# A change to a kernel

A Trainium2 kernel in Tile. Each change is traced through the code before it is run; then its result is given, and at the end why.

## The inputs

From the reference program:

~~~python
D_MODEL = 1024
BATCH = 1
SEQ = 512
DEPTH = 2
N_MIXERS = 2
PLE_DIM = 256
ATT_HEADS = 16
ATT_HEAD_DIM = 64
ATT_WIDTH = ATT_HEADS * ATT_HEAD_DIM
QUERY_BLOCK = 128
REC_HEADS = 8
REC_KEY_DIM = 128
REC_VAL_DIM = 128
REC_WIDTH = REC_HEADS * REC_KEY_DIM
REC_VWIDTH = REC_HEADS * REC_VAL_DIM
CHUNK = 64
N_ATT_LAYERS = (DEPTH + 1) // 2
N_REC_LAYERS = DEPTH // 2
EPS = 1e-6
kernel_name = "fox_hgrn2_interleaved_hybrid"
_drawn_inputs = setup_inputs
def setup_inputs(seed: int = 0) -> dict:
    key = jax.random.key(seed)
    ks = jax.random.split(key, 14)
    nrm = jax.random.normal
    D = D_MODEL
    return {
        "x": nrm(ks[0], (BATCH, SEQ, D), jnp.float32),
        "p": nrm(ks[1], (DEPTH, BATCH, SEQ, PLE_DIM), jnp.float32),
        "norm_pre": 1.0 + 0.05 * nrm(ks[2], (DEPTH, D), jnp.float32),
        "norm_post": 1.0 + 0.05 * nrm(ks[3], (DEPTH, D), jnp.float32),
        "att_w_in": nrm(ks[4], (N_ATT_LAYERS, D, 4 * ATT_WIDTH + ATT_HEADS), jnp.float32) * D ** -0.5,
        "att_b_f": jax.random.uniform(ks[5], (N_ATT_LAYERS, ATT_HEADS), jnp.float32, 1.0, 6.0),
        "att_w_out": nrm(ks[6], (N_ATT_LAYERS, ATT_WIDTH, D), jnp.float32) * ATT_WIDTH ** -0.5,
        "rec_w_in": nrm(ks[7], (N_REC_LAYERS, D, 2 * REC_WIDTH + 2 * REC_VWIDTH), jnp.float32) * D ** -0.5,
        "rec_lb": 1.0 + 0.1 * nrm(ks[8], (DEPTH, REC_WIDTH), jnp.float32),
        "rec_out_norm": 1.0 + 0.05 * nrm(ks[9], (N_REC_LAYERS, REC_VAL_DIM), jnp.float32),
        "rec_w_out": nrm(ks[10], (N_REC_LAYERS, REC_VWIDTH, D), jnp.float32) * REC_VWIDTH ** -0.5,
        "ple_w_proj": nrm(ks[11], (DEPTH, PLE_DIM, D), jnp.float32) * PLE_DIM ** -0.5,
        "ple_w_gate": nrm(ks[12], (DEPTH, D, D), jnp.float32) * D ** -0.5,
    }
def setup_inputs(seed=0):
    import zlib
    import numpy as np
    out = dict(_drawn_inputs(seed))
    spreads = {}
    factors = {}
    for name, (base, spread) in spreads.items():
        noise = np.random.default_rng([zlib.crc32(name.encode()), seed]).standard_normal(out[name].shape)
        drawn = base * np.exp(spread * noise) if base else spread * noise
        out[name] = __import__('jax').numpy.asarray(drawn.astype(out[name].dtype))
    for name, factor in factors.items():
        out[name] = (out[name] * factor).astype(out[name].dtype)
    return out
~~~

## The kernel

This version passes the check below. Parts that the changes do not touch are left out, as marked.

~~~python
from contextlib import ExitStack, nullcontext
from functools import partial
from itertools import islice
import concourse.bass as bass
import concourse.tile as tile
from concourse import mybir
from concourse.masks import make_identity, make_causal_mask
from concourse._compat import with_exitstack
F32 = mybir.dt.float32
F32R = mybir.dt.float32r
BF16 = mybir.dt.bfloat16
U8 = mybir.dt.uint8
AF = mybir.ActivationFunctionType
ALU = mybir.AluOpType
AX = mybir.AxisListType.X
PE, DVE = mybir.EngineType.PE, mybir.EngineType.DVE
PSUM = bass.MemoryType.PSUM
P = 128
S = 512
D = 1024
KT = D // P
NT = S // P
EPS = 1e-6
NEG = -1e30
LB_MIN = 0.34
NWAKE = 9
LEAD = 6
REC = [(4, 4, 8)] * 6 + [(4, 4, 5), (3, 3, 9)]
FILL_END = (2, 2, 2, 0, 2, 0, 2, 0, 2, 3, 1, 1, 0, 0)
EARLY, LATE = (0, 1, 2), (3, 4, 5, 6, 7)
C_NPRE = (0, 8)
C_NPOST = (16, 24)
C_LB0, C_LB1 = 32, 40
C_OG = 48
C_BF = 49
NVEC = 50
@with_exitstack
def tile_fox_hgrn2(
    ctx: ExitStack,
    tc: tile.TileContext,
    xT: bass.AP,
    pT: bass.AP,
    vec: bass.AP,
    wfl: bass.AP,
    wA0: bass.AP,
    wB0: bass.AP,
    wA1: bass.AP,
    wB1: bass.AP,
    wo: bass.AP,
    wgC: bass.AP,
    wgA: bass.AP,
    wpl: bass.AP,
    out: bass.AP,
):
    nc = tc.nc
    ve, ac, gp, pe = nc.vector, nc.scalar, nc.gpsimd, nc.tensor
    const = ctx.enter_context(tc.tile_pool(name="const", bufs=1))
    big = ctx.enter_context(tc.tile_pool(name="big", bufs=1))
    wp = ctx.enter_context(tc.tile_pool(name="wp", bufs=3))
    tmp = ctx.enter_context(tc.tile_pool(name="tmp", bufs=2))
    small = ctx.enter_context(tc.tile_pool(name="small", bufs=4))
    ps = ctx.enter_context(tc.tile_pool(name="ps", bufs=4, space=PSUM))
    def psA():
        return ps.tile([P, S], F32, name="psA", tag="A", bufs=2)
    def psB():
        return ps.tile([P, S], F32, name="psB", tag="B", bufs=6)
    vecs = const.tile([P, NVEC], F32, name="vecs")
    nc.sync.dma_start(vecs, vec)
    idle = const.tile([P, S], BF16, name="idle")
    ve.memset(idle, 0.0)
    seed = const.tile([P, 1], F32, name="seed")
# ... lines 72 to 74 left out
    for _ in range(NWAKE):
        pe.matmul(out=wake, lhsT=idle[:, 0:P], rhs=idle, start=True, stop=True)
    ident = const.tile([P, P], F32, name="ident")
    make_identity(nc, ident)
    cmask = const.tile([P, S], BF16, name="cmask")
    gp.memset(cmask, 0.0)
    make_causal_mask(nc, cmask[:, S - P:S], -NEG)
    ones1 = const.tile([P, 1], F32, name="ones1")
    gp.memset(ones1, 1.0)
    mhalf = const.tile([P, NT], F32, name="mhalf")
    gp.memset(mhalf, -0.5)
    def col(c):
        return vecs[:, c:c + 1]
    def first(on=True):
        return tc.high_priority() if on else nullcontext()
    def fetch(ap):
        raw = wp.tile([P, D], F32, name="w_raw", tag="w_raw")
        nc.sync.dma_start(raw, ap)
        return raw
    def load_w(ap, dst=None, raw=None, eng=ve):
        if raw is None:
            raw = fetch(ap)
        if dst is None:
            dst = (wp.tile([P, D], F32R, name="w_hi", tag="w_hi", bufs=2),
                   wp.tile([P, D], F32R, name="w_lo", tag="w_lo", bufs=2))
        hi, lo = dst
        if isinstance(hi, list):
            for i in range(2):
                split(hi[i], lo[i], raw[:, i * S:(i + 1) * S], eng)
        else:
            split(hi, lo, raw, eng)
        return hi, lo
    def kcols(w, k):
        if isinstance(w, list):
            return w[k // 4][:, k % 4 * P:(k % 4 + 1) * P]
        return w[:, k * P:(k + 1) * P]
    def three(out_ps, sta, mov, start, stop):
        pe.matmul(out=out_ps, lhsT=sta[0], rhs=mov[0], start=start, stop=False)
        pe.matmul(out=out_ps, lhsT=sta[1], rhs=mov[0], start=False, stop=False)
        pe.matmul(out=out_ps, lhsT=sta[0], rhs=mov[1], start=False, stop=stop)
    def steps(o, w, src, done):
        for k in range(KT):
            three(o, (kcols(w[0], k), kcols(w[1], k)), (src[0][k], src[1][k]), k == 0, k == KT - 1)
            if k == KT - 1:
                done(o)
            yield
    def lin_a(w, src, alloc=psA):
        o = alloc()
        for _ in steps(o, w, src, lambda o: None):
            pass
        return o
    class Fill:
        def __init__(self):
            self.gens = []
        def add(self, *gens):
            self.gens.extend(gens)
        def run(self, n=1000):
            while n and self.gens:
                try:
                    next(self.gens[0])
                    n -= 1
                except StopIteration:
                    self.gens.pop(0)
    def lin_c(ws, src):
        banks = [psA(), psA(), psB(), psB()]
        for k in range(KT):
            (hi, lo), j = ws[k // 2], k % 2
            cs = [slice(j * S + o * P, j * S + (o + 1) * P) for o in range(4)]
            for b, c in zip(banks, cs):
                pe.matmul(out=b, lhsT=hi[:, c], rhs=src[0][k], start=k == 0, stop=False)
                pe.matmul(out=b, lhsT=lo[:, c], rhs=src[0][k], start=False, stop=False)
            for b, c in zip(banks, cs):
                pe.matmul(out=b, lhsT=hi[:, c], rhs=src[1][k], start=False, stop=k == KT - 1)
        return banks
    def lin_b_tok(chunks, src, half, ready=(), between=None, at=0):
        banks = [psA(), psA(), psB(), psB()] if half % 2 == 0 else [psB() for _ in range(4)]
        for kp in range(4):
            w = ready[kp] if kp < len(ready) else None
            if not isinstance(w, tuple):
                w = load_w(chunks[kp], raw=w)
            for j in range(2):
                k = 2 * kp + j
                f = slice(j * 512, (j + 1) * 512)
                for t in range(NT):
                    c = slice(t * P, (t + 1) * P)
                    three(banks[t], (src[0][k][:, c], src[1][k][:, c]), (w[0][:, f], w[1][:, f]), k == 0, k == KT - 1)
            if between and kp == at:
# ... lines 162 to 164 left out
    def t2(name, dt=F32):
        turn[0] = (turn[0] + 1) % turn[1]
        return tmp.tile([P, S], dt, name=name, tag=f"t2{turn[0]}", bufs=1)
    class Stat:
        def __init__(self):
            self.acc = tmp.tile([P, S], F32, name="ss_acc", tag="ss_acc", bufs=1)
            self.n = 0
            self.rest = self.part = None
        def add(self, src, last=False):
            if self.n == 0:
                ac.activation(out=self.acc, in_=src, func=AF.Square)
            else:
                sq = t2("sq")
                with first(last):
                    ac.activation(out=sq, in_=src, func=AF.Square)
                if last:
                    self.part = sq
                else:
                    ve.tensor_tensor(out=self.acc, in0=self.acc, in1=sq, op=ALU.add)
            self.n += 1
        def mean(self, src, rest):
            ss = psB()
            for t in range(NT):
                pe.matmul(out=ss[:, t:t + 1], lhsT=src[:, t * P:(t + 1) * P], rhs=ones1, start=True, stop=True)
            ms = small.tile([P, NT], F32, name="ms", tag="ms")
            if rest is None:
                ve.tensor_scalar(out=ms, in0=ss[:, 0:NT], scalar1=1.0 / D, scalar2=EPS, op0=ALU.mult, op1=ALU.add)
            else:
                ve.scalar_tensor_tensor(out=ms, in0=ss[:, 0:NT], scalar=1.0 / D, in1=rest, op0=ALU.mult, op1=ALU.add)
            return ms
        def most(self):
            self.rest = self.mean(self.acc, None)
        def rstd(self):
            ms = self.mean(self.part or self.acc, self.rest)
            r = small.tile([P, NT], F32, name="rs", tag="rs")
            gp.tensor_tensor(out=r, in0=ms, in1=mhalf, op=ALU.pow)
            return r
    def spread(r, copy=True):
        rb = psB()
        for t in range(NT):
            pe.matmul(out=rb[:, t * P:(t + 1) * P], lhsT=r[:, t:t + 1].broadcast_to([P, P]), rhs=ident, start=True, stop=True)
        if not copy:
            return rb
        rs = tmp.tile([P, S], F32, name="rbc", tag="rbc", bufs=1)
        ac.copy(rs, rb)
        return rs
    def slots(tag, dt=F32R, ks=range(KT)):
        return [big.tile([P, S], dt, name=f"{tag}{k}", tag=f"{tag}{k}") for k in ks]
    def pair_big(tag):
        return slots(tag + "h"), slots(tag + "l")
    def split(dst_hi, dst_lo, src, eng=ve):
        ins = ac.copy(dst_hi, src)
        eng.tensor_tensor(out=dst_lo, in0=src, in1=dst_hi.bitcast(F32), op=ALU.subtract)
        return ins
    def split_scaled(dst_hi, dst_lo, src, s):
        if isinstance(s, float):
            ins = ac.mul(dst_hi, src, s)
        else:
            ins = ac.activation(out=dst_hi, in_=src, func=AF.Copy, scale=s)
        ve.scalar_tensor_tensor(out=dst_lo, in0=src, scalar=s, in1=dst_hi.bitcast(F32), op0=ALU.mult, op1=ALU.subtract)
        return ins.ins
    def scaled_norm(dst, k, src, gcol, rb):
        un = t2("un")
        ve.scalar_tensor_tensor(out=un, in0=src, scalar=col(gcol + k), in1=rb, op0=ALU.mult, op1=ALU.mult)
        split(dst[0][k], dst[1][k], un)
    class Ahead:
        def __init__(self, layer, y, ple):
            self.st = self.zg = None
            self.layer, self.y, self.ple = layer, y, ple
            self.begun = []
        def load(self, o, dst=None, eng=ve):
            self.begun.append(self.out(o, load_w(wo[self.layer, o], dst, eng=eng)))
        def room(self, mem):
            self.mem = mem
        def load1(self):
            self.load(1, (self.mem[0][0:2], self.mem[1][0:2]), gp if self.layer == 0 else ve)
        def load_emb(self, part):
            raw = fetch((pT[self.layer], wpl[self.layer, 0], wpl[self.layer, 1])[part])
            for k in range(2):
                b = 2 + 2 * part + k
                split(self.mem[0][b], self.mem[1][b], raw[:, k * S:(k + 1) * S], gp if self.layer == 0 else ve)
        def embed(self, o, done):
            hi, lo = self.mem
            b = psB()
            c = slice(o % 4 * P, (o % 4 + 1) * P)
            for k in range(2):
                w = 4 + o // 4 * 2 + k
                three(b, (hi[w][:, c], lo[w][:, c]), (hi[2 + k], lo[2 + k]), k == 0, k == 1)
                if k == 1:
                    done(b)
                yield
        def early(self, o):
            yield from self.embed(o, lambda b: ac.copy(self.ple(o), b))
        def out(self, o, w=None):
            w = w or load_w(wo[self.layer, o])
            yield from steps(psB() if o in (2, 3) else psA(), w, self.y, lambda b: self.evac(o, b))
        def evac(self, o, b):
            self.st.add(b, last=o == KT - 1)
            with first(o == KT - 1):
                ac.activation(out=self.zg[o], in_=b, func=AF.Copy, scale=col(C_NPOST[self.layer] + o))
    def layer_tail(layer, h, ah, zg, last=False):
        st = ah.st = Stat()
        ah.zg, hm = zg, ah.mem
        for g in ah.begun:
            for _ in g:
                pass
        for o in range(len(ah.begun), KT - 1):
            eng = gp if not last and o == len(ah.begun) else ve
            for _ in ah.out(o, load_w(wo[layer, o], eng=eng)):
                pass
        eb = []
        fill = Fill()
        fill.add(*[ah.embed(o, eb.append) for o in LATE])
        with tc.manual_schedule(engines={PE}):
            for _ in ah.out(KT - 1):
                pass
            st.most()
            fill.run(2)
            with first():
                rs = st.rstd()
            fill.run(4)
            with first():
                rb = spread(rs, copy=False)
            fill.run()
        ws = [load_w(wgC[layer, c]) for c in range(2)]
        raws = [fetch(wgC[layer, c]) for c in range(2, 4)]
        def low(k):
            ve.tensor_tensor(out=hm[1][k], in0=h[k], in1=hm[0][k].bitcast(F32), op=ALU.subtract)
        with tc.manual_schedule(engines={DVE}):
            for k in range(KT):
                with first():
                    t = t2("zn")
                    ve.tensor_tensor(out=t, in0=rb, in1=zg[k], op=ALU.mult)
                    ve.tensor_tensor(out=h[k], in0=h[k], in1=t, op=ALU.add)
                    ac.copy(hm[0][k], h[k])
                    if k:
                        low(k - 1)
                if k in (4, 6):
                    ws.append(load_w(None, raw=raws[k // 2 - 2]))
            with first():
                low(KT - 1)
        for o, b in zip(LATE, eb):
            ac.copy(ah.ple(o), b)
        def gated(o, b, f=slice(0, S)):
            sg = t2("sgm")[:, f]
            ac.activation(out=sg, in_=b[:, f], func=AF.Sigmoid)
            ve.tensor_tensor(out=sg, in0=sg, in1=ah.ple(o)[:, f], op=ALU.mult)
            ve.tensor_tensor(out=h[o][:, f], in0=h[o][:, f], in1=sg, op=ALU.add)
            if last:
                nc.sync.dma_start(out[o][:, f], h[o][:, f])
            else:
                nxt(o)
        if not last:
            xg = pair_big("b2")
            stn = Stat()
            def nxt(o):
                split_scaled(xg[0][o], xg[1][o], h[o], col(C_NPRE[1] + o))
                stn.add(h[o])
        banks = lin_c(ws, hm)
        ws = [load_w(wgA[layer, o]) for o in range(2)]
        for o, b in enumerate(banks):
            gated(o, b)
        for o in range(4, KT):
            w = ws.pop(0)
            if last and o == KT - 1:
                for i in range(2):
                    f = slice(i * S // 2, (i + 1) * S // 2)
                    b = psA()
                    for k in range(KT):
                        three(b[:, f], (kcols(w[0], k), kcols(w[1], k)), (hm[0][k][:, f], hm[1][k][:, f]), k == 0, k == KT - 1)
                    gated(o, b, f)
            else:
                b = lin_a(w, hm)
                if o + 2 < KT:
                    ws.append(load_w(wgA[layer, o - 2]))
                gated(o, b)
        return None if last else (xg, stn)
    h = slots("h", F32)
    xg = pair_big("b2")
    st = Stat()
    w_raw = wp.tile([P, D], F32, name="w_raw", tag="w_raw")
    w_first = (wp.tile([P, D], F32R, name="w_hi", tag="w_hi", bufs=2),
               wp.tile([P, D], F32R, name="w_lo", tag="w_lo", bufs=2))
    ready = [w_first]
    made_x = []
    for k in range(KT):
        if k < 2:
            f = slice(k * S, (k + 1) * S)
            nc.sync.dma_start(w_raw[:, f], wB0[0][:, f])
        nc.sync.dma_start(h[k], xT[:, k, :])
        made_x.append(split_scaled(xg[0][k], xg[1][k], h[k], col(C_NPRE[0] + k)))
        if k < 2:
            ve.tensor_copy(w_first[0][:, f], w_raw[:, f])
            ve.tensor_tensor(out=w_first[1][:, f], in0=w_raw[:, f], in1=w_first[0][:, f].bitcast(F32), op=ALU.subtract)
        if k in (3, 5):
            ready.append(fetch(wB0[k // 2]))
    v = [s.rearrange("p (h two d) -> p h two d", two=2, d=64) for s in slots("b3h") + slots("b3l")]
    def evac_v(half, banks):
        for t in range(NT):
            bv = banks[t].rearrange("p (h d) -> p h d", d=64)
            for q in range(2):
                d = v[4 * t + 2 * half + q]
                split_scaled(d[:, :, 0, :], d[:, :, 1, :], bv[:, 4 * q:4 * q + 4, :], r0[:, t:t + 1])
    def squares():
        with tc.issue_after(made_x[3]):
            for k in range(KT):
                st.add(h[k])
    banks = lin_b_tok(wB0[0:4], xg, 0, ready, squares, 2)
    r0 = st.rstd()
    rb = []
    banks1 = lin_b_tok(wB0[4:8], xg, 1, between=lambda: rb.append(spread(r0)))
    evac_v(0, banks)
    u = pair_big("b1")
    for k in range(KT):
        scaled_norm(u, k, h[k], C_NPRE[0], rb[0])
    evac_v(1, banks1)
    att = ctx.enter_context(ExitStack())
    ap_ = att.enter_context(tc.tile_pool(name="att", bufs=2))
    wf = ap_.tile([P, KT, 16], F32, name="wf", tag="wf", bufs=1)
    nc.sync.dma_start(wf, wfl)
    wfs = ap_.tile([P, KT, P], F32R, name="wfs", tag="PTh")
    ve.memset(wfs.bitcast(F32), 0.0)
    split(wfs[:, :, 0:16], wfs[:, :, 32:48], wf)
    fb = psA()
    for k in range(KT):
# ... lines 390 to 395 left out
    ve.tensor_tensor(out=z, in0=fb[0:nh, :], in1=z, op=ALU.add)
    za = t2("fla")[0:nh, :]
    ve.scalar_tensor_tensor(out=za, in0=z, scalar=-1.0, in1=z, op0=ALU.mult, op1=ALU.max)
    expz = ac.activation(out=za, in_=za, func=AF.Exp, scale=-1.0)
    def vrow(c):
        return vecs[:, c:c + 8]
    with tc.issue_after(expz.ins):
        lbt = const.tile([P, 8], F32, name="lbt")
        oml = const.tile([P, 8], F32, name="oml")
        e0 = const.tile([P, 8], F32, name="e0")
        e1 = const.tile([P, 8], F32, name="e1")
        mx = const.tile([P, 8], F32, name="mx")
        ve.tensor_tensor(out=mx, in0=vrow(C_LB0), in1=vrow(C_LB1), op=ALU.max)
        ve.tensor_tensor(out=e0, in0=vrow(C_LB0), in1=mx, op=ALU.subtract)
        ve.tensor_tensor(out=e1, in0=vrow(C_LB1), in1=mx, op=ALU.subtract)
        ac.activation(out=e0, in_=e0, func=AF.Exp)
        ac.activation(out=e1, in_=e1, func=AF.Exp)
        ve.tensor_tensor(out=mx, in0=e0, in1=e1, op=ALU.add)
        ve.reciprocal(out=mx, in_=mx)
        ve.tensor_tensor(out=e0, in0=e0, in1=mx, op=ALU.mult)
        ve.tensor_tensor(out=e1, in0=e1, in1=mx, op=ALU.mult)
        ve.tensor_tensor(out=e1, in0=e0, in1=e1, op=ALU.add)
        ve.tensor_tensor(out=lbt, in0=e1, in1=e0, op=ALU.subtract)
        ve.tensor_scalar(out=oml, in0=lbt, scalar1=-1.0, scalar2=1.0, op0=ALU.mult, op1=ALU.add)
    ac.activation(out=za, in_=za, func=AF.Ln, bias=1.0)
    ve.scalar_tensor_tensor(out=z, in0=z, scalar=0.0, in1=za, op0=ALU.min, op1=ALU.subtract)
# ... lines 422 to 424 left out
    ve.tensor_tensor_scan(out=ccum, data0=onesr, data1=z, initial=0.0, op0=ALU.mult, op1=ALU.add)
    ch = ap_.tile([P, S], F32R, name="ch", tag="qh", bufs=1)[0:nh, :]
    cl = ap_.tile([P, S], F32R, name="cl", tag="ql", bufs=1)[0:nh, :]
    split(ch, cl, ccum)
    cc = ap_.tile([2 * nh, S], F32R, name="cc", bufs=1)
    nc.sync.dma_start(cc[0:2 * nh:2, :].bitcast(F32), ch.bitcast(F32))
# ... lines 431 to 433 left out
    def out_gate(o):
        ac.activation(out=gs[o], in_=lin_a(wg[o] if o < 2 else load_w(wA0[16 + o]), u), func=AF.Silu)
    for o in range(KT - 1):
        out_gate(o)
    turn[:] = 0, 2
    one_f = t2("one_f")
    gp.memset(one_f, 0.0)
    gp.memset(one_f[0:2, :], 1.0)
    qB, kB = [], []
    for b in range(2):
        if b == 0:
            qB.append([ap_.tile([P, S], F32R, name=f"qB{hh}", bufs=1) for hh in range(2)])
            kB.append([ap_.tile([P, S], F32R, name=f"kB{hh}", bufs=1) for hh in range(2)])
        else:
            qB.append([tmp.tile([P, S], F32R, name="qB2", tag=f"t2{2 + hh}", bufs=1) for hh in range(2)])
            kB.append([tmp.tile([P, S], F32R, name="kB2", tag=t, bufs=1) for t in ("rbc", "ss_acc")])
        gp.tensor_copy(qB[b][0][64:128, :], one_f[0:64, :])
        gp.tensor_copy(qB[b][1][0:64, :], one_f[0:64, :])
        gp.tensor_copy(kB[b][1][0:64, :], one_f[64:128, :])
    qk = slots("h")
    rows = ((slice(0, 64), slice(64, 128), slice(0, 66), 64), (slice(64, 128), slice(0, 64), slice(0, 128), 0))
    def place(dst, src):
        nc.sync.dma_start(dst.bitcast(F32), src.bitcast(F32))
    def project(pr):
        b = pr % 2
        qks[pr] = [(qk[4 * b + 2 * hh], qk[4 * b + 2 * hh + 1]) for hh in range(2)]
        qh = ap_.tile([P, S], F32R, name="qh", bufs=1)
        ql = ap_.tile([P, S], F32R, name="ql", bufs=1)
        def done_q(qp):
            with first():
                split_scaled(qh, ql, qp, -0.125)
            for hh, (qA, kA) in enumerate(qks[pr]):
                own, oth, kk, c0 = rows[hh]
                place(qA[own, :], qh[own, :])
                place(qA[oth, :], ql[own, :])
                place(qB[b][hh][own, :], qh[own, :])
                hd = 2 * pr + hh
                place(kB[b][hh][c0:c0 + 2, :], cc[2 * hd:2 * hd + 2, :])
        yield from steps(psA(), load_w(wA0[pr]), u, done_q)
        kh = ap_.tile([P, S], F32R, name="kh", bufs=1)
        kl = ap_.tile([P, S], F32R, name="kl", bufs=1)
        def done_k(kp):
            with first():
                made[pr] = split(kh, kl, kp).ins
            for hh, (qA, kA) in enumerate(qks[pr]):
                own, oth, kk, c0 = rows[hh]
                place(kA[own, :], kh[own, :])
                place(kA[oth, :], kh[own, :])
                place(kB[b][hh][own, :], kl[own, :])
        yield from steps(psA(), load_w(wA0[8 + pr]), u, done_k)
    qks = {}
    made = {}
# ... lines 486 to 488 left out
    def score(pr, hh, qt):
        own, oth, kk, c0 = rows[hh]
        qA, kA = qks[pr][hh]
        W = (qt + 1) * P
        qs = slice(qt * P, W)
        sc = psB()
        pe.matmul(out=sc[:, :W], lhsT=qA[:, qs], rhs=kA[:, :W], start=True, stop=False)
        pe.matmul(out=sc[:, :W], lhsT=qB[pr % 2][hh][kk, qs], rhs=kB[pr % 2][hh][kk, :W], start=False, stop=True)
        nm = small.tile([P, 1], F32, name="nm", tag="nm", bufs=6)
        pp = ap_.tile([P, S], F32, name="pp", tag="pp", bufs=3)
        ve.tensor_tensor_reduce(out=pp[:, :W], in0=sc[:, :W], in1=cmask[:, S - W:S], op0=ALU.add, op1=ALU.min, scale=1.0, scalar=-NEG, accum_out=nm)
        den = small.tile([P, 1], F32, name="den", tag="den", bufs=6)
        ac.activation(out=pp[:, :W], in_=pp[:, :W], func=AF.Exp, bias=nm, scale=-1.0, accum_out=den)
        rden = small.tile([P, 1], F32, name="rden", tag="rden", bufs=6)
        ve.reciprocal(out=rden, in_=den)
        ve.tensor_scalar(out=pp[:, :W], in0=pp[:, :W], scalar1=rden, scalar2=None, op0=ALU.mult)
        pps[pr, hh, qt] = pp
    def flip(pr, hh, qt):
        own, oth, kk, c0 = rows[hh]
        if qt == 0:
            PTs[pr, hh] = (ap_.tile([P, 13, P], F32R, name="PTh", tag="PTh"),
                       ap_.tile([P, 13, P], F32R, name="PTl", tag="PTl"))
# ... lines 511 to 513 left out
        for kt in range(qt + 1):
            pe.transpose(out=tp[:, kt * P:(kt + 1) * P], in_=pp[:, kt * P:(kt + 1) * P], identity=ident)
        bl = slice(qt, qt + 3 * qt + 1, 3)
        tv = tp.rearrange("p (b t) -> p b t", t=P)[:, 0:qt + 1, :]
        split(PTh[:, bl, :], PTl[:, bl, :], tv)
    def values(pr, hh):
        own, oth, kk, c0 = rows[hh]
        PTh, PTl = PTs.pop((pr, hh))
        av = psB()
        hd = 2 * pr + hh
        for kt in range(NT):
            o = av[:, kt * P:]
            bl = slice(4 * kt, 3 * kt + NT)
            vhl = v[4 * kt + hd // 4][:, hd % 4, :, :].rearrange("p two d -> p (two d)")
            pe.matmul(out=o, lhsT=vhl, rhs=PTh[:, bl, :], start=kt == 0, stop=False)
            pe.matmul(out=o, lhsT=vhl, rhs=PTl[:, bl, :], start=False, stop=kt == NT - 1)
        if hh == 0:
            gated_t[0] = t2("gated")
        gated = gated_t[0]
        ac.copy(gated[own, :], av[64:128, :])
        ve.tensor_tensor(out=gated[own, :], in0=av[0:64, :], in1=gated[own, :], op=ALU.add)
        if hh == 1:
            a[1].extend(slots("b2l", F32R, [pr]))
            ve.tensor_tensor(out=gated, in0=gated, in1=gs[pr], op=ALU.mult)
            split(a[0][pr], a[1][pr], gated)
    units = [(pr, hh, qt) for pr in range(8) for qt in range(NT) for hh in range(2)]
    LAG = 3
    N = len(units)
    LOADS = {N - 7: 0, N - 6: 1, N - 5: 3, N - 2: 2}
    fill = Fill()
    ple0 = {}
    def ple_l0(o):
        if o not in ple0:
            ple0[o] = slots("b3l", F32, [o])[0]
        return ple0[o]
    with tc.manual_schedule(engines={PE}):
        fill.add(project(0))
        fill.run()
        out_gate(KT - 1)
        fill.add(*[project(pr) for pr in range(1, 8)])
        fill.run(LEAD)
        for i in range(N + LAG + 1):
            if i == N - 14:
                ah = Ahead(0, a, ple_l0)
                ah.load(0)
            if i == N - 10:
                ah.room(pair_big("b1"))
                fill.add(islice(ah.begun[0], 6), *[ah.early(o) for o in EARLY], islice(ah.begun[0], 1))
            if i in LOADS:
                with tc.issue_after(made[7]):
                    (ah.load1 if LOADS[i] == 3 else partial(ah.load_emb, LOADS[i]))()
                if LOADS[i] == 3:
                    fill.add(islice(ah.begun[1], 7))
            if i < N:
                score(*units[i])
            if LAG <= i < N + LAG:
                flip(*units[i - LAG])
            fill.run(2 if i < N - 10 else FILL_END[i - N + 10])
            if i > LAG and units[i - LAG - 1][2] == NT - 1:
                values(*units[i - LAG - 1][:2])
        fill.run()
    h = slots("h", F32)
    for k in range(KT):
        nc.sync.dma_start(h[k], xT[:, k, :])
    att.close()
    turn[1] = 4
    l1 = ctx.enter_context(tc.tile_pool(name="l1", bufs=1))
    sums = att.enter_context(tc.tile_pool(name="sums", bufs=1))
    TH = S // 2
    SM_D, SM_E, SM_F, SM_G = range(4)
    a_sum = [[sums.tile([P, 4, TH], F32R, name=f"as{q}{k}") for k in range(4)] for q in range(2)]
    def tsum(q, c):
        return (l1, sums)[q].tile([P, D], F32, name=f"tsum{q}{c}", tag=f"tsum{q}{c}")
    def pair(k):
        un = []
        for b in (k, k + 4):
            un.append(t2("un"))
            ac.mul(un[-1], h[b], col(C_NPRE[1] + b))
        a11, a21, a12, a22 = [x[:, i * TH:(i + 1) * TH] for x in un for i in range(2)]
        sm = tsum(1, k % 2).rearrange("p (j t) -> p j t", t=TH)
        ve.tensor_tensor(out=sm[:, SM_D, :], in0=a21, in1=a22, op=ALU.subtract)
        ve.tensor_tensor(out=sm[:, SM_E, :], in0=sm[:, SM_D, :], in1=a11, op=ALU.subtract)
        ve.tensor_tensor(out=sm[:, SM_F, :], in0=a11, in1=a21, op=ALU.subtract)
        ve.tensor_tensor(out=sm[:, SM_G, :], in0=a12, in1=sm[:, SM_E, :], op=ALU.add)
        split(a_sum[0][k], a_sum[1][k], sm)
    xg, st = layer_tail(0, h, ah, slots("b3h", F32))
    lmin = const.tile([P, 1], F32, name="lmin")
    ve.tensor_reduce(out=lmin, in_=lbt, axis=AX, op=ALU.min)
    lps = psB()
    pe.transpose(out=lps[0:1, 0:P], in_=lmin, identity=ident)
    lall = const.tile([1, 1], F32, name="lall")
    ve.tensor_reduce(out=lall, in_=lps[0:1, 0:P], axis=AX, op=ALU.min)
    okt = const.tile([1, 1], mybir.dt.int32, name="okt")
    ve.tensor_scalar(out=okt, in0=lall, scalar1=LB_MIN, scalar2=None, op0=ALU.is_ge)
    ok = nc.values_load(okt, min_val=0, max_val=1)
    it = slots("b3h", F32)
    sg = slots("b3l", F32)
    u = pair_big("b1")
    def operand(kind, k):
        if isinstance(kind, int):
            return [a_sum[q][k][:, kind, :] for q in range(2)]
        row, c = kind
        return [xg[q][k + 4 * c][:, row * TH:(row + 1) * TH] for q in range(2)]
    def product(kind, ws):
        banks = [psB(), psB()]
        for k in range(4):
            w, f = ws[k // 2], slice(k % 2 * S, (k % 2 + 1) * S)
            hi, lo = operand(kind, k)
            for t in range(2):
                c = slice(t * P, (t + 1) * P)
                three(banks[t], (hi[:, c], lo[:, c]), (w[0][:, f], w[1][:, f]), k == 0, k == 3)
        return banks
    def block(i, j, c):
        return wB1[8 + 4 * j + 2 * i + c]
    def more(dst, ap):
        gp.dma_start(dst, ap, accum_op=ALU.add)
        return dst
    CH = range(2)
    def gates(dst):
        def C(i, j, t):
            return dst[2 * (2 * i + t) + j]
        def plus(i, j, bank, src, op=ALU.add):
            for t in CH:
                ve.tensor_tensor(out=C(i, j, t), in0=bank[t], in1=C(*src, t), op=op)
        def end(i, j):
            for t in CH:
                q = 2 * i + t
                ac.activation(out=C(i, j, t), in_=C(i, j, t), func=AF.Silu, scale=r1[:, q:q + 1])
        def loads(raws):
            return [load_w(None, raw=raw) for raw in raws]
        t1 = [tsum(0, c) for c in CH]
        t2s = [tsum(1, c) for c in CH]
# ... lines 646 to 648 left out
        for c in CH:
            more(t1[c], block(0, 1, c))
        p1 = product((0, 0), w)
        w = [load_w(block(1, 0, c)) for c in CH]
# ... lines 653 to 657 left out
        for c in CH:
            nc.sync.dma_start(t2s[c], block(1, 1, c))
            more(t2s[c], t1[c])
        plus(0, 0, p2, (1, 0))
        end(0, 0)
        p3 = product(SM_G, w)
        for c in CH:
            more(b22[c], block(0, 1, c))
        w = loads(t2s)
        p6 = product(SM_E, w)
        for c in CH:
            more(t2s[c], block(1, 0, c))
        w = loads(b22)
        plus(1, 0, p6, (1, 0))
# ... lines 672 to 683 left out
    def evac_tok(half, banks):
        for t in range(NT):
            ac.activation(out=it[2 * t + half], in_=banks[t], func=AF.Copy, scale=r1[:, t:t + 1])
    with tc.manual_schedule(engines={PE}):
        banks = lin_b_tok(wB1[0:4], xg, 0)
        r1 = st.rstd()
        rb = []
        banks1 = lin_b_tok(wB1[4:8], xg, 1, between=lambda: rb.append(spread(r1)))
        evac_tok(0, banks)
        for k in range(4):
# ... lines 694 to 699 left out
    att.close()
    y = pair_big("b2")
    class Head:
        pass
    w_f0 = load_w(wA1[8], [l1.tile([P, D], F32R, name=f"w_f0{q}", tag=f"tsum0{q}") for q in range(2)])
    def general(rp):
        NL = 7
        masks = []
        for lv in range(NL):
            L = 1 << lv
            nb = P // (2 * L)
            mf = rp.tile([P, nb, L], F32, name="mf", tag="mf")
            gp.memset(mf, 1.0)
            gp.affine_select(out=mf, in_=mf, compare_op=ALU.is_ge, fill=0.0, base=0, pattern=[[-2 * L, nb], [0, L]], channel_multiplier=1)
            gp.affine_select(out=mf, in_=mf, compare_op=ALU.is_ge, fill=0.0, base=L - 1, pattern=[[2 * L, nb], [0, L]], channel_multiplier=-1)
            mk = rp.tile([P, NT, 64], U8, name=f"mk{lv}", bufs=1)
            mfl = mf.rearrange("p b l -> p (b l)")
            for c in range(NT):
                ve.tensor_copy(mk[:, c, :], mfl)
            masks.append(mk.rearrange("p c x -> p (c x)"))
        def start(hd):
            H = Head()
            H.hd = hd
            H.hc = slice((hd % 4) * P, (hd % 4 + 1) * P)
            fp = lin_a(w_f0 if hd == 0 else load_w(wA1[8 + hd]), u)
            qp = lin_a(load_w(wA1[hd]), u)
            H.q0 = rp.tile([P, S], F32, name="q0", tag="q0")
            ac.copy(H.q0, qp)
            H.K = rp.tile([P, S], F32, name="K", tag="K", bufs=3)
            ac.activation(out=H.K, in_=fp, func=AF.Sigmoid, scale=-1.0)
            ve.tensor_scalar(out=H.K, in0=H.K, scalar1=oml[:, hd:hd + 1], scalar2=None, op0=ALU.mult)
            f = rp.tile([P, S], F32, name="f", tag="f")
            ac.activation(out=f, in_=fp, func=AF.Sigmoid)
            ve.tensor_scalar(out=f, in0=f, scalar1=oml[:, hd:hd + 1], scalar2=lbt[:, hd:hd + 1], op0=ALU.mult, op1=ALU.add)
            H.Q = rp.tile([P, S], F32, name="Q", tag="Q", bufs=3)
# ... lines 735 to 737 left out
        def diag(H):
            H.ST = rp.tile([P, S], F32, name="ST", tag="ST")
            dg = psB()
            for c in range(NT):
                cs = slice(c * P, (c + 1) * P)
                pe.matmul(out=dg[:, cs], lhsT=H.K[:, cs], rhs=H.q0[:, cs], start=True, stop=True)
            ve.tensor_tensor(out=H.ST.rearrange("p (c t) -> p c t", t=P), in0=dg.rearrange("p (c t) -> p c t", t=P),
                             in1=ident.unsqueeze(1).broadcast_to([P, NT, P]), op=ALU.mult)
        def level(H, lv):
            L = 1 << lv
# ... lines 748 to 760 left out
            nt = rp.tile([P, n2], F32, name="tot", tag=f"tot{lv}")
# ... lines 762 to 765 left out
        def turn(H):
            kt_ps = psB()
            for c in range(NT - 1):
                cs = slice(c * P, (c + 1) * P)
                pe.transpose(out=kt_ps[:, cs], in_=H.K[:, cs], identity=ident)
            H.KTt = rp.tile([P, (NT - 1) * P], F32, name="KTt", tag="KTt")
            ac.copy(H.KTt, kt_ps[:, 0:(NT - 1) * P])
            H.yt = rp.tile([P, NT, P], F32, name="yt", tag="yt")
            H.ssq = small.tile([P, NT], F32, name="ssq", tag="ssq")
            H.state = None
        def chunk(H, c):
            cs = slice(c * P, (c + 1) * P)
            iv = it[2 * c + H.hd // 4][:, H.hc]
            if c < NT - 1:
# ... lines 780 to 785 left out
            if c < NT - 1:
                ns = rp.tile([P, P], F32, name="state", tag="state", bufs=4)
                if H.state is None:
                    ve.tensor_copy(ns, sp[:, 0:P])
                else:
                    ve.scalar_tensor_tensor(out=ns, in0=H.state, scalar=H.tot[:, c:c + 1], in1=sp[:, 0:P], op0=ALU.mult, op1=ALU.add)
                H.state = ns
            sq = rp.tile([P, P], F32, name="osq", tag="osq")
            ac.copy(H.yt[:, c, :], o[:, 0:P])
            ac.activation(out=sq, in_=o[:, 0:P], func=AF.Square, accum_out=H.ssq[:, c:c + 1])
        def finish(H):
            hd = H.hd
            ms = small.tile([P, NT], F32, name="oms", tag="oms")
            ve.tensor_scalar(out=ms, in0=H.ssq, scalar1=1.0 / P, scalar2=EPS, op0=ALU.mult, op1=ALU.add)
            ro = small.tile([P, NT], F32, name="ro", tag="ro")
            gp.tensor_tensor(out=ro, in0=ms, in1=mhalf, op=ALU.pow)
            tp = psB()
            for c in range(NT):
                ve.scalar_tensor_tensor(out=H.yt[:, c, :], in0=H.yt[:, c, :], scalar=ro[:, c:c + 1], in1=sg[2 * c + hd // 4][:, H.hc], op0=ALU.mult, op1=ALU.mult)
                pe.transpose(out=tp[:, c * P:(c + 1) * P], in_=H.yt[:, c, :], identity=ident)
            split_scaled(y[0][hd], y[1][hd], tp, col(C_OG))
# ... lines 807 to 823 left out
    def bounded(rp):
        keep = rp.tile([P, NT, P], U8, name="keep", bufs=1)
        STs = []
        tri = t2("tri")[:, 0:P]
        gp.memset(tri, 1.0)
        gp.affine_select(out=tri, in_=tri, compare_op=ALU.is_ge, fill=0.0, base=0, pattern=[[1, P]], channel_multiplier=-1)
        for c in range(NT):
            ve.tensor_copy(keep[:, c, :], tri)
        for b in range(2):
            z = rp.tile([P, S], F32, name=f"STf{b}", bufs=1)
            gp.memset(z, 0.0)
            STs.append(z)
        zero = rp.tile([P, P], F32, name="zero", bufs=1)
        gp.memset(zero, 0.0)
        def fstart(hd):
            H = Head()
            H.hd = hd
            H.hc = slice((hd % 4) * P, (hd % 4 + 1) * P)
            heads.append(H)
            def done(fp):
                k = rp.tile([P, S], F32, name="k", tag="k")
                ac.activation(out=k, in_=fp, func=AF.Sigmoid, scale=-1.0)
                f = rp.tile([P, S], F32, name="f", tag="f")
# ... lines 847 to 849 left out
                H.t0 = small.tile([P, NT], F32, name="t0", tag="t0")
                m = rp.tile([P, NT, 32], F32, name="m", tag="m")
                ve.tensor_tensor(out=m, in0=fv[:, :, 0:32], in1=fv[:, :, 32:64], op=ALU.mult)
                n = 16
                while n >= 1:
                    ve.tensor_tensor(out=m[:, :, 0:n] if n > 1 else H.t0.unsqueeze(2), in0=m[:, :, 0:n], in1=m[:, :, n:2 * n], op=ALU.mult)
                    n //= 2
                rt0 = small.tile([P, NT], F32, name="rt0", tag="rt0")
                ve.reciprocal(out=rt0, in_=H.t0)
                R = rp.tile([P, S], F32, name="R", tag="R")
                for c in range(NT):
                    cs = slice(c * P, (c + 1) * P)
                    ve.tensor_tensor_scan(out=R[:, cs], data0=f[:, cs], data1=zero, initial=rt0[:, c:c + 1], op0=ALU.mult, op1=ALU.add)
                H.w = small.tile([P, NT - 1], F32, name="wst", tag="wst")
                ve.tensor_tensor(out=H.w, in0=R.rearrange("p (c t) -> p c t", t=P)[:, 0:NT - 1, P - 1], in1=H.t0[:, 1:NT], op=ALU.mult)
                H.R = R
                H.K = rp.tile([P, S], F32, name="K", tag="K")
                for c in range(NT):
                    cs = slice(c * P, (c + 1) * P)
                    ve.reciprocal(out=H.K[:, cs], in_=R[:, cs])
                ve.scalar_tensor_tensor(out=H.K, in0=k, scalar=oml[:, hd:hd + 1], in1=H.K, op0=ALU.mult, op1=ALU.mult)
            yield from steps(psA(), w_f0 if hd == 0 else load_w(wA1[8 + hd]), u, done)
        def fquery(hd):
            H = heads[hd]
            H.Q = rp.tile([P, S], F32, name="Q", tag="Q")
            yield from steps(psA(), load_w(wA1[hd]), u, lambda qp: ve.tensor_tensor(out=H.Q, in0=qp, in1=H.R, op=ALU.mult))
        def products(H):
            H.ST = STs[H.hd % 2]
            g = psB()
            for c in range(NT):
                cs = slice(c * P, (c + 1) * P)
                pe.matmul(out=g[:, cs], lhsT=H.K[:, cs], rhs=H.Q[:, cs], start=True, stop=True)
            with first():
                ve.copy_predicated(H.ST, keep.rearrange("p c t -> p (c t)"), g)
            kt_ps = psB()
            for c in range(NT - 1):
                cs = slice(c * P, (c + 1) * P)
                pe.transpose(out=kt_ps[:, cs], in_=H.K[:, cs], identity=ident)
            H.KTt = rp.tile([P, (NT - 1) * P], F32, name="KTt", tag="KTt")
            with first():
                ac.copy(H.KTt, kt_ps[:, 0:(NT - 1) * P])
        def vals(H, c):
            return it[2 * c + H.hd // 4][:, H.hc]
        def states(H):
            sp = psB()
            H.state = []
            for c in range(NT - 1):
                cs = slice(c * P, (c + 1) * P)
                pe.matmul(out=sp[:, cs], lhsT=H.KTt[:, cs], rhs=vals(H, c), start=True, stop=True)
            t = sp[:, 0:P]
            for c in range(NT - 1):
                with first():
                    if c:
                        prev, part = t, sp[:, c * P:(c + 1) * P]
                        t = rp.tile([P, P], F32, name="sum", tag="sum")
                        if c == 1:
                            ve.tensor_tensor(out=t, in0=part, in1=H.state[0], op=ALU.add)
                        else:
                            ve.scalar_tensor_tensor(out=t, in0=prev, scalar=H.w[:, c - 1:c], in1=part, op0=ALU.mult, op1=ALU.add)
                    ns = rp.tile([P, P], F32, name="state", tag="state", bufs=6)
                    ac.activation(out=ns, in_=t, func=AF.Copy, scale=H.w[:, c:c + 1])
                H.state.append(ns)
        def outputs(H):
            H.o = psB()
            H.ssq = small.tile([P, NT], F32, name="ssq", tag="ssq")
            for c in range(NT):
                cs = slice(c * P, (c + 1) * P)
                tc.keep_in_program_order(pe.matmul(out=H.o[:, cs], lhsT=H.ST[:, cs], rhs=vals(H, c), start=True, stop=c == 0))
                if c:
                    tc.keep_in_program_order(pe.matmul(out=H.o[:, cs], lhsT=H.Q[:, cs], rhs=H.state[c - 1], start=False, stop=True))
            for c in range(NT):
                sq = rp.tile([P, P], F32, name="osq", tag="osq")
                with first():
                    ac.activation(out=sq, in_=H.o[:, c * P:(c + 1) * P], func=AF.Square, accum_out=H.ssq[:, c:c + 1])
        def finish(H):
            hd = H.hd
            ms = small.tile([P, NT], F32, name="oms", tag="oms")
            ve.tensor_scalar(out=ms, in0=H.ssq, scalar1=1.0 / P, scalar2=EPS, op0=ALU.mult, op1=ALU.add)
            ro = small.tile([P, NT], F32, name="ro", tag="ro")
            gp.tensor_tensor(out=ro, in0=ms, in1=mhalf, op=ALU.pow)
            yt = rp.tile([P, NT, P], F32, name="yt", tag="yt")
            tp = psB()
            for c in range(NT):
                cs = slice(c * P, (c + 1) * P)
                with first():
                    ve.scalar_tensor_tensor(out=yt[:, c, :], in0=H.o[:, cs], scalar=ro[:, c:c + 1], in1=sg[2 * c + hd // 4][:, H.hc], op0=ALU.mult, op1=ALU.mult)
            for c in range(NT):
                cs = slice(c * P, (c + 1) * P)
                pe.transpose(out=tp[:, cs], in_=yt[:, c, :], identity=ident)
            with first():
                split_scaled(y[0][hd], y[1][hd], tp, col(C_OG))
        heads = []
        ah = Ahead(1, y, ple_l1)
        with tc.manual_schedule(engines={PE}):
            fill = Fill()
            fill.add(fstart(0), fquery(0), fstart(1))
            fill.run()
            for hd in range(8):
                H = heads[hd]
                if hd < 7:
                    fill.add(fquery(hd + 1))
                if hd < 6:
                    fill.add(fstart(hd + 2))
                products(H)
                fill.run(REC[hd][0])
                if hd == 6:
                    ah.load(0)
                if hd:
                    finish(heads[hd - 1])
                states(H)
                fill.run(REC[hd][1])
                if hd == 6:
                    ah.room(u)
                    for part in range(2):
                        ah.load_emb(part)
                    ah.load1()
                    fill.add(*[ah.early(o) for o in EARLY], islice(ah.begun[0], 7), islice(ah.begun[1], 7))
                outputs(H)
                fill.run(REC[hd][2])
            ah.load_emb(2)
            finish(heads[7])
        return ah
    def ple_l1(o):
        return sg[2 * o if o < 4 else 2 * o - 7]
    with tc.If(ok > 0) as cmp:
        with tc.tile_pool(name="rec", bufs=2) as rp:
            ah = bounded(rp)
        layer_tail(1, h, ah, it, last=True)
    with cmp.Else():
        with tc.tile_pool(name="rec", bufs=2) as rp:
            general(rp)
        ah = Ahead(1, y, ple_l1)
        ah.load(0)
        ah.room(u)
        ah.load1()
        for part in range(3):
            ah.load_emb(part)
        for o in EARLY:
            for _ in ah.early(o):
                pass
        layer_tail(1, h, ah, it, last=True)
_INS = ["xT", "pT", "vec", "wfl", "wA0", "wB0", "wA1", "wB1", "wo", "wgC", "wgA", "wpl"]
def _lay_a(w):
    import numpy as np
    n = w.shape[1] // 128
    return np.ascontiguousarray(w.reshape(8, 128, n, 128).transpose(2, 1, 0, 3)).reshape(n, 128, 1024)
def _lay_b(w):
    import numpy as np
    kp, n = w.shape[0] // 256, w.shape[1] // 512
    return np.ascontiguousarray(w.reshape(kp, 2, 128, n, 512).transpose(3, 0, 2, 1, 4)).reshape(n * kp, 128, 1024)
def kernel(x, p, norm_pre, norm_post, att_w_in, att_b_f, att_w_out, rec_w_in, rec_lb,
           rec_out_norm, rec_w_out, ple_w_proj, ple_w_gate):
    import numpy as np
    import concourse.bacc as bacc
    from concourse.bass_utils import run_bass_kernel_spmd
    f = {k: np.asarray(v) for k, v in dict(
        x=x, p=p, norm_pre=norm_pre, norm_post=norm_post, att_w_in=att_w_in, att_b_f=att_b_f,
        att_w_out=att_w_out, rec_w_in=rec_w_in, rec_lb=rec_lb, rec_out_norm=rec_out_norm,
        rec_w_out=rec_w_out, ple_w_proj=ple_w_proj, ple_w_gate=ple_w_gate).items()}
    wi0, wi1 = f["att_w_in"][0], f["rec_w_in"][0]
    vec = np.zeros((128, NVEC), f["norm_pre"].dtype)
    for layer in range(2):
        vec[:, C_NPRE[layer]:C_NPRE[layer] + 8] = f["norm_pre"][layer].reshape(8, 128).T
        vec[:, C_NPOST[layer]:C_NPOST[layer] + 8] = f["norm_post"][layer].reshape(8, 128).T
    vec[:, C_LB0:C_LB0 + 8] = f["rec_lb"][0].reshape(8, 128).T
    vec[:, C_LB1:C_LB1 + 8] = f["rec_lb"][1].reshape(8, 128).T
# ... lines 1016 to 1019 left out
    data = {
        "xT": np.ascontiguousarray(f["x"][0].T.reshape(8, 128, 512).transpose(1, 0, 2)),
        "pT": np.ascontiguousarray(f["p"][:, 0].transpose(0, 2, 1).reshape(2, 2, 128, 512).transpose(0, 2, 1, 3)).reshape(2, 128, 1024),
        "vec": vec,
        "wfl": np.ascontiguousarray(wi0[:, 4096:].reshape(8, 128, 16).transpose(1, 0, 2)),
        "wA0": np.concatenate([_lay_a(wi0[:, 0:1024]), _lay_a(wi0[:, 1024:2048]), _lay_a(wi0[:, 3072:4096])]),
# ... lines 1026 to 1035 left out
    for name in _INS:
        a = data[name]
        arrays[f"in_{name}_dram"] = a
        args.append(nc.dram_tensor(f"in_{name}_dram", a.shape, mybir.dt.from_np(a.dtype), kind="ExternalInput").ap())
    args.append(nc.dram_tensor("out_0_dram", (8, 128, 512), F32, kind="ExternalOutput").ap())
# ... lines 1041 to 1046 left out
~~~

## The check

Each version is built for the chip and then run in the instruction-level simulator with its race detector on. The run must end, and the outputs must be finite and agree with the reference within bounds. A version can fail by a data race, a semaphore race, a deadlock, NaN or inf, wrong values, a read of memory that it has not written, or a refusal by the build. The simulator fills memory that was never written with NaN and refuses most reads of bytes that still belong to an earlier tile. Tile gives a tile its slot at its first write; tiles of one tag take their slots in the order in which the code first writes them, while other ready work may be reordered; a deadlock over slots is found when the kernel is built. The race detector takes semaphore waits and drains, with what follows from them, as order. Queue order serves between TensorE's matmuls and transposes, except in the row-tile case below; on another engine it does not order a compute instruction's write after an earlier compute instruction's read, whatever the distance. It also counts as data races, when nothing orders them, two engines on one PSUM bank and 32-partition quadrant, reads included; two matmuls from different row tiles of one tiling mode into one bank and quadrant; and two Pool instructions in which different Q7 cores both read or both write the same 16 partitions, the cores being counted from each operand's start partition. A wait on an engine's compute instruction covers its earlier compute instructions. Most reads of SBUF or PSUM bytes last written under another tensor's name are refused, padding included.

## Change 1, to the kernel above

~~~diff
--- before.py
+++ after.py
@@ -1,5 +1,4 @@
 from contextlib import ExitStack, nullcontext
-from functools import partial
 from itertools import islice
 import concourse.bass as bass
 import concourse.tile as tile
@@ -25,7 +24,7 @@
 LB_MIN = 0.34
 NWAKE = 9
 LEAD = 6
-REC = [(4, 4, 8)] * 6 + [(4, 4, 5), (3, 3, 9)]
+REC = [(4, 4, 8)] * 6 + [(4, 4, 5), (3, 3, 10)]
 FILL_END = (2, 2, 2, 0, 2, 0, 2, 0, 2, 3, 1, 1, 0, 0)
 EARLY, LATE = (0, 1, 2), (3, 4, 5, 6, 7)
 C_NPRE = (0, 8)
@@ -236,13 +235,14 @@
             self.begun.append(self.out(o, load_w(wo[self.layer, o], dst, eng=eng)))
         def room(self, mem):
             self.mem = mem
-        def load1(self):
-            self.load(1, (self.mem[0][0:2], self.mem[1][0:2]), gp if self.layer == 0 else ve)
+        def more(self, o):
+            f = slice(2 * o - 2, 2 * o)
+            self.load(o, (self.mem[0][f], self.mem[1][f]))
         def load_emb(self, part):
             raw = fetch((pT[self.layer], wpl[self.layer, 0], wpl[self.layer, 1])[part])
             for k in range(2):
                 b = 2 + 2 * part + k
-                split(self.mem[0][b], self.mem[1][b], raw[:, k * S:(k + 1) * S], gp if self.layer == 0 else ve)
+                split(self.mem[0][b], self.mem[1][b], raw[:, k * S:(k + 1) * S])
         def embed(self, o, done):
             hi, lo = self.mem
             b = psB()
@@ -272,17 +272,19 @@
             eng = gp if not last and o == len(ah.begun) else ve
             for _ in ah.out(o, load_w(wo[layer, o], eng=eng)):
                 pass
+            if o < 6:
+                ah.load_emb(o - 3)
         eb = []
         fill = Fill()
-        fill.add(*[ah.embed(o, eb.append) for o in LATE])
+        fill.add(*[ah.early(o) for o in EARLY], *[ah.embed(o, eb.append) for o in LATE])
         with tc.manual_schedule(engines={PE}):
             for _ in ah.out(KT - 1):
                 pass
             st.most()
-            fill.run(2)
+            fill.run(4)
             with first():
                 rs = st.rstd()
-            fill.run(4)
+            fill.run(6)
             with first():
                 rb = spread(rs, copy=False)
             fill.run()
@@ -539,7 +541,7 @@
     units = [(pr, hh, qt) for pr in range(8) for qt in range(NT) for hh in range(2)]
     LAG = 3
     N = len(units)
-    LOADS = {N - 7: 0, N - 6: 1, N - 5: 3, N - 2: 2}
+    LOADS = {N - 9: 1, N - 5: 2}
     fill = Fill()
     ple0 = {}
     def ple_l0(o):
@@ -558,12 +560,14 @@
                 ah.load(0)
             if i == N - 10:
                 ah.room(pair_big("b1"))
-                fill.add(islice(ah.begun[0], 6), *[ah.early(o) for o in EARLY], islice(ah.begun[0], 1))
+                fill.add(islice(ah.begun[0], 6))
             if i in LOADS:
                 with tc.issue_after(made[7]):
-                    (ah.load1 if LOADS[i] == 3 else partial(ah.load_emb, LOADS[i]))()
-                if LOADS[i] == 3:
-                    fill.add(islice(ah.begun[1], 7))
+                    ah.more(LOADS[i])
+                if LOADS[i] == 1:
+                    fill.add(islice(ah.begun[1], 6), islice(ah.begun[0], 1), islice(ah.begun[1], 1))
+                else:
+                    fill.add(islice(ah.begun[2], 7))
             if i < N:
                 score(*units[i])
             if LAG <= i < N + LAG:
@@ -960,13 +964,12 @@
                 fill.run(REC[hd][1])
                 if hd == 6:
                     ah.room(u)
-                    for part in range(2):
-                        ah.load_emb(part)
-                    ah.load1()
-                    fill.add(*[ah.early(o) for o in EARLY], islice(ah.begun[0], 7), islice(ah.begun[1], 7))
+                    for o in range(1, 3):
+                        ah.more(o)
+                    b0, b1, b2 = ah.begun
+                    fill.add(islice(b0, 6), islice(b1, 6), islice(b0, 1), islice(b1, 1), islice(b2, 7))
                 outputs(H)
                 fill.run(REC[hd][2])
-            ah.load_emb(2)
             finish(heads[7])
         return ah
     def ple_l1(o):
@@ -981,12 +984,8 @@
         ah = Ahead(1, y, ple_l1)
         ah.load(0)
         ah.room(u)
-        ah.load1()
-        for part in range(3):
-            ah.load_emb(part)
-        for o in EARLY:
-            for _ in ah.early(o):
-                pass
+        for o in range(1, 3):
+            ah.more(o)
         layer_tail(1, h, ah, it, last=True)
 _INS = ["xT", "pT", "vec", "wfl", "wA0", "wB0", "wA1", "wB1", "wo", "wgC", "wgA", "wpl"]
 def _lay_a(w):
~~~

### Trace

1. Hunks in order.
- The `partial` import is dropped; its only use goes too.
- `REC[7][2]` goes from 9 to 10 fill steps.
- `load1` becomes `more(o)`, splitting `wo[layer, o]` into `mem[q][2o-2:2o]`. `load_emb` now subtracts on `ve`.
- `layer_tail` loop: `if o < 6: ah.load_emb(o - 3)` is added. It touches tag `w_raw` and `mem` slots 2..7.
- The tail fill gains the `early` generators (tag B banks, `ple` tiles); runs of 4 and 6.
- `LOADS = {N-9: 1, N-5: 2}`; the attention fill carries only `begun[0..2]`.
- `bounded` and the Else branch: `more(1)`, `more(2)`; no `load_emb`, no `early`.

2. Does the new method `more` clash with the function `more(dst, ap)`? One is always called as `ah.more`, the other bare inside `gates`. The names live in separate scopes.

3. `mem` slots. `more(1)` writes slots 0,1 and `more(2)` writes slots 2,3. `begun` has 3 entries, so the tail loop runs o = 3,4,5,6, and `load_emb` gets parts 0,1,2, writing `b = 2 + 2*part + k`: slots 2,3; 4,5; 6,7. Part 0 overwrites the weights of `out(2)`. Are those still needed? `for g in ah.begun: for _ in g` exhausts `out(2)` first, and the tiles are the same objects, so Tile places the write after those matmul reads. `embed` reads slots 2,3 and `4 + o//4*2 + k` = 4..7, all written in the loop before `fill` runs. In layer 0 the b1 tiles are new, and their first write waits for `u` to be released. `fill.add(project(0))` is drained before the loop. The other projects make 7×16 = 112 steps: `LEAD` 6 plus 2×54 = 114, so `u` is finished by i = 53, before `more(1)` at i = 55.

4. Tag A (bufs 2) and `a[k]` in the attention fill, N = 64. `values(pr, hh)` runs at i = 8pr+10+hh, so `a[6]` is written at i = 59 and `a[7]` at i = 67. `FILL_END` is indexed by i−54:
- i = 54 to 56: six steps of `b0`, k = 0..5, plus any of the 2 spare steps (the queue was empty, so none carry over).
- i = 58: `b1` k0,1. i = 60: k2,3. i = 62: k4,5.
- i = 63: `b0` k6, `b1` k6, `b2` k0. `a[6]` exists by then.
- i = 64, 65: `b2` k1, k2. The final `fill.run()` finishes k3..6 after i = 67.
`b0` and `b1` hold both A slots; `b2` takes `psB()` through `o in (2, 3)`. k = 7 runs only in the tail, after `a[7]` is written. No operand is read early.

5. Layer 1, `bounded`. At hd = 6 the fill holds `fquery(7)`, 8 steps, consumed by runs of 4 and 4 before `more` overwrites `u`. Then 5 + 3 + 3 + 10 = 21 steps match 6+6+1+1+7 = 21. `y[5]` is written at hd = 6 after the first run; step 6 (`b0` k5) comes at hd = 7. `y[6]` is written by `finish(heads[6])` after step 8; k6 first appears at step 13. The order holds.

6. Tag B (bufs 6) in the tail's manual PE schedule. `out(7)` uses psA. `most()` takes `ss`, freed by a DVE op. `fill.run(4)` runs `early(0)`, `early(1)`; each bank is freed by its own `ac.copy`. `rstd` takes a second `ss`. `fill.run(6)` runs `early(2)`, `embed(3)`, `embed(4)`. `spread` takes `rb`. `fill.run()` runs `embed(5..7)`. Long-lived banks: five `eb` plus `rb` = 6, equal to `bufs`. The last, `embed(7)`, needs `early(2)`'s bank released, so everything hangs on the `early` copies being able to write their `ple` tile.

7. The `early` copies in layer 0: `ac.copy(self.ple(o), b)` with `ple0[o] = slots("b3l", F32, [o])[0]`, tags b3l0..2, pool `big` bufs 1. Previous holders are the `v` tiles 8..10, last read in `values`, before the tail. Lines 431 to 433, where `gs` gets its tags, and 486 to 488 are left out. `zg` is b3h, a different tag. The copies can get their slots.

8. Layer 1 `ple_l1(o)` = `sg[0], sg[2], sg[4]`: existing tiles, last read by `finish(heads[7])` (`sg[2c+1]`) or earlier heads. The write now comes later than before, after every read in program order.

9. The LATE copies come after the DVE manual block. They read `eb` and free banks for `lin_c`, which takes psA×2 and psB×2. `rb` is freed by the DVE block; the LATE copies depend on nothing from `lin_c`. The DVE block needs `rb` (PE, before `embed(5)`), and `load_w(wgC)` on tags `w_hi`/`w_lo` (bufs 2). c = 0,1 need the slots of `wo[6]`, `wo[7]`, released before. The loads at k = 4 and 6 need slots of `ws[0]`, `ws[1]`, released after `lin_c` k = 1 and 3. Those need two B banks while `rb` is still live (until k = 7). The banks come from the LATE `ac.copy`s, which depend only on `eb` and free `ple` slots; ScalarE is outside both manual schedules, so ready copies may be moved ahead. The holding count here, five `eb` plus `rb`, is what step 6 found, and freed banks arrive without DVE k ≥ 4. No cycle forms.

10. `hm = ah.mem` is overwritten by `ac.copy(hm[0][k], h[k])` and `low(k)`. Slots 2..7 are now read by eight embeds, all emitted before that block; Tile adds the write-after-read waits. PE order: embeds precede `lin_c`, and they need only banks. `embed(7)` needs a sixth bank, available per step 6 without any `hm` write. In `embed(5..7)` the live set grows 3 → 6, never 7.

11. Tag `w_raw` (bufs 3): each `load_emb` fetch is consumed by its splits. Part 0's split waits on `out(2)` matmuls, which precede `out(3)` on PE and need no raw slot. `w_hi`: `begun[0]` holds one slot until k7; o = 3 takes the other. In attention `ah.load(0)` at i = 50 shares the tag with `project(7)`'s k weights, unchanged in position.

12. Engines and statistics. Splits moved from `gp` to `ve` read and write SBUF from partition 0. `load_w` takes the list branch for `hi`, and `kcols` indexes `k // 4` in the two tiles. `Stat.add` order remains o = 0..7, with `last` only at 7. `bounded`'s pool `rp` holds none of the `begun` tiles. No allocation is added.

13. Forecast. No uninitialised read, index fault or slot cycle was found. The riskiest new access is `load_emb(0)` rewriting `mem` slots 2,3 that held `wo[layer, 2]`; it is closed by `for g in ah.begun: for _ in g: pass`, which emits all readers first. The remaining exposure is tag B sitting at exactly six live banks. The version is expected to pass.

Verdict before the run: it passes the check (chance of passing: 82 in 100).

### Result

The version passed the check. It also gave the right result on a Trainium2 chip.

## Why change 1 passed

A near version read memory that it had not written, or went out of bounds:

~~~text
RuntimeError: Attempt to read data for sbuf tensor b2h6_4403 (id: 837) accessed memory that's potentially conflicting with
  - b2h6_3397 (line 211, id: 675)
~~~

From that version to this one:

~~~diff
--- before.py
+++ after.py
@@ -967,5 +967,6 @@
                     for o in range(1, 3):
                         ah.more(o)
-                    fill.add(*[islice(g, 7) for g in ah.begun])
+                    b0, b1, b2 = ah.begun
+                    fill.add(islice(b0, 6), islice(b1, 6), islice(b0, 1), islice(b1, 1), islice(b2, 7))
                 outputs(H)
                 fill.run(REC[hd][2])
~~~

The tightest place is the fill order in `bounded`. `Ahead.out` step k reads `y[0][k]` and `y[1][k]`, and `y[6]` is first written by `finish(heads[hd - 1])` at hd = 7. The queue is empty when the begun generators are added at hd = 6. `REC` then runs 5 steps, and 3 more at hd = 7, so steps 1 to 8 are emitted before that `finish`.

The near version's `islice(g, 7)` makes step 7 `b0` k = 6, a read of `b2h6` before `split_scaled(y[0][hd], y[1][hd], tp, col(C_OG))` writes it. Tile gives a slot at first write, and the check refuses most reads of bytes that still belong to an earlier tile, this matmul's read among them. The message names `b2h6_4403` against `b2h6_3397`, that is, `y[0][6]` (from `y = pair_big("b2")`) against an earlier tile of the same tag, which in the printed code is `xg[0][6]` from `layer_tail(0, ...)`.

The line that holds is `fill.add(islice(b0, 6), islice(b1, 6), islice(b0, 1), islice(b1, 1), islice(b2, 7))`: steps 7 and 8 become `b1` k = 0 and 1, and k = 6 first comes at step 13. The original kernel also had `islice(ah.begun[0], 7)`, protected by six `ah.early` steps ahead of it, which this change moved to the tail. The rule comes from the code and the check. The near version on a chip: not run.

The trace in hindsight. The forecast was right. Step 5 decided it: `y[6]` is written after fill step 8, k6 first appears at step 13, and 5+3+3+10 = 21. Step 13 ranked `load_emb(0)` as the riskiest access; the near version's run points to the `y[6]` ordering instead. Step 7 rested partly on left-out lines (the `gs` tags), and step 4 on the unprinted definition of `a`. Step 9 guessed that Tile moves the LATE copies ahead; step 11 assumed PE order outside a manual schedule. The successful build settles that six live tag B banks form no slot cycle.

To carry over. When steps are removed from or reordered in a counted fill queue of interleaved matmul generators, number the steps against the run counts. Confirm that each step reading operand tile k is emitted after the call that first writes that tile.
